# A change to a kernel

A Trainium2 kernel in raw Bass. Each change is traced through the code before it is run; then its result is given, and at the end why.

## The inputs

From the reference program:

~~~python
D_MODEL = 2048
BATCH = 1
SEQ = 256
DEPTH = 1
HEAD_DIM = 128
N_HEADS = D_MODEL // HEAD_DIM
MIX_W = N_HEADS * HEAD_DIM
A_HEADS = 3 * N_HEADS // 8
C_HEADS = N_HEADS // 4
B_HEADS = N_HEADS - A_HEADS - C_HEADS
A_W = A_HEADS * HEAD_DIM
B_W = B_HEADS * HEAD_DIM
C_W = C_HEADS * HEAD_DIM
DIL_PATTERNS = ((128, 1), (512, 4), (2048, 16))
BAND_BLK = 128
NSA_KV = 2
NSA_GROUP = B_HEADS // NSA_KV
KV_W = NSA_KV * HEAD_DIM
CMP_LEN = 32
CMP_STRIDE = 16
SLC_LEN = 64
SLC_TOPN = 8
NSA_WINDOW = 512
FORCE = 1e4
MOBA_BLK = 256
MOBA_TOPK = 3
GATHER_QBLK = 16
REL_BUCKETS = 32
REL_MAX_DIST = 1024
PEER_HEADS = 8
PEER_NKEYS = 128
PEER_EXPERTS = PEER_NKEYS * PEER_NKEYS
PEER_DQ = 256
PEER_TOPK = 16
PEER_TOKBLK = 128
PLE_DIM = 256
EPS = 1e-6
PROJ_SPLITS = (A_W, A_W, A_W, B_W, KV_W, KV_W, KV_W, KV_W, KV_W, KV_W, 3 * B_HEADS, C_W, C_W, C_W)
PROJ_COLS = sum(PROJ_SPLITS)
PROJ_BOUNDS = tuple(int(c) for c in np.cumsum(PROJ_SPLITS)[:-1])
_drawn_inputs = setup_inputs
def setup_inputs(seed: int = 0) -> dict:
    key = jax.random.key(seed)
    k = jax.random.split(key, 20)
    f32 = jnp.float32
    def nrm(kk, shape, scale):
        return jax.random.normal(kk, shape, f32) * scale
    return {
        'x': nrm(k[0], (BATCH, SEQ, D_MODEL), 1.0),
        'p': nrm(k[1], (DEPTH, BATCH, SEQ, PLE_DIM), 1.0),
        'ln_mix': 1.0 + nrm(k[2], (DEPTH, D_MODEL), 0.02),
        'w_in': nrm(k[3], (DEPTH, D_MODEL, PROJ_COLS), D_MODEL ** -0.5),
        'cmp_wk': nrm(k[4], (DEPTH, CMP_LEN, HEAD_DIM, HEAD_DIM), (CMP_LEN * HEAD_DIM) ** -0.5),
        'cmp_wv': nrm(k[5], (DEPTH, CMP_LEN, HEAD_DIM, HEAD_DIM), (CMP_LEN * HEAD_DIM) ** -0.5),
        'cmp_pos': nrm(k[6], (DEPTH, CMP_LEN, HEAD_DIM), 0.1),
        'out_norm': 1.0 + nrm(k[7], (DEPTH, MIX_W), 0.02),
        'w_out': nrm(k[8], (DEPTH, MIX_W, D_MODEL), MIX_W ** -0.5),
        'rel_bias': nrm(k[9], (REL_BUCKETS, N_HEADS), 0.5),
        'ln_ffn': 1.0 + nrm(k[10], (DEPTH, D_MODEL), 0.02),
        'peer_wq': nrm(k[11], (DEPTH, D_MODEL, PEER_HEADS * PEER_DQ), D_MODEL ** -0.5),
        'peer_keys': nrm(k[12], (DEPTH, PEER_HEADS, 2, PEER_NKEYS, PEER_DQ // 2), (PEER_DQ // 2) ** -0.5),
        'peer_u': nrm(k[13], (DEPTH, PEER_EXPERTS, D_MODEL), D_MODEL ** -0.5),
        'peer_v': nrm(k[14], (DEPTH, PEER_EXPERTS, D_MODEL), PEER_HEADS ** -0.5),
        'ln_ple': 1.0 + nrm(k[15], (DEPTH, D_MODEL), 0.02),
        'ple_gate': nrm(k[16], (DEPTH, D_MODEL, D_MODEL), D_MODEL ** -0.5),
        'ple_proj': nrm(k[17], (DEPTH, PLE_DIM, D_MODEL), PLE_DIM ** -0.5),
        'ln_final': 1.0 + nrm(k[18], (D_MODEL,), 0.02),
    }
def setup_inputs(seed=0):
    import zlib
    import numpy as np
    out = dict(_drawn_inputs(seed))
    spreads = {}
    factors = {'out_norm': 2.83, 'ln_ffn': 8.617, 'ln_ple': 64.0, 'ln_final': 8.126}
    for name, (base, spread) in spreads.items():
        noise = np.random.default_rng([zlib.crc32(name.encode()), seed]).standard_normal(out[name].shape)
        drawn = base * np.exp(spread * noise) if base else spread * noise
        out[name] = __import__('jax').numpy.asarray(drawn.astype(out[name].dtype))
    for name, factor in factors.items():
        out[name] = (out[name] * factor).astype(out[name].dtype)
    return out
~~~

## The kernel

This version passes the check below. Parts that the changes do not touch are left out, as marked.

~~~python
import math
import numpy as np
import concourse.bass as bass
from concourse import mybir
SEQ, D, HD = 256, 2048, 128
P = 128
TT = SEQ // P
KT = D // P
A_H, B_H, C_H, KV = 6, 6, 4, 2
NH = A_H + B_H + C_H
GROUP = B_H // KV
GATES = 3 * B_H
# ... lines 13 to 15 left out
PEER_H, NKEYS, TOPK = 8, 128, 16
# ... lines 17 to 28 left out
UNITS = VCC + C_H
GATE_COL = QC * P
V_UNITS = [*range(VA, VA + A_H), *range(VS, VS + KV), *range(VW, VW + KV), *range(VCC, VCC + C_H)]
CHUNK_K, CHUNK_C = 8, 256
WQ_K = 4
RING = 4
GRING = 8
SLOTS = PEER_H * TOPK
# ... lines 37 to 72 left out
class Steps:
# ... lines 74 to 83 left out
    def enter(self, turn, per_turn):
        self.before, self.per_turn = self.n, per_turn
        self.base, self.n = self.before + turn * per_turn, 0
# ... lines 87 to 89 left out
def build(nc, x, p, ln_mix, w_in, cmp_wk, cmp_wv, cmp_pos, out_norm, w_out, rel_bias, ln_ffn, peer_wq,
# ... lines 91 to 104 left out
    KB = 1024
# ... lines 106 to 109 left out
    raw = [at(f"raw{r}", (40 + 8 * r) * KB, [P, CHUNK_K, CHUNK_C]) for r in range(RING)]
# ... lines 111 to 127 left out
    wqraw = [at(f"wqraw{r}", (40 + 4 * r) * KB, [P, WQ_K, CHUNK_C]) for r in range(RING)]
    wqlo = [at(f"wqlo{r}", (40 + 4 * r) * KB, [P, WQ_K, CHUNK_C], f32r) for r in range(RING)]
# ... lines 130 to 143 left out
    early_rows = rows[:5] + [at(f"early_rows{r}", (72 + 8 * (r - 5)) * KB, [P, D]) for r in range(5, GRING)]
# ... lines 145 to 176 left out
    cand = place("cand", [P, TOPK, TOPK])
    cand2 = place("cand2", [P, TOPK, TOPK])
    pick = place("pick", [P, 2, TOPK, TOPK])
# ... lines 180 to 197 left out
    top = place("top", [P, 2, TOPK])
    topi = place("topi", [P, 2, TOPK], u32)
    topf = place("topf", [P, 2, TOPK])
    best = place("best", [P, TOPK])
    bestj = place("bestj", [P, TOPK], u32)
    bidx = place("bidx", [P, 2, TOPK], u32)
    bidxf = place("bidxf", [P, 2, TOPK])
    picked = place("picked", [P, 2, TOPK])
    row4 = place("row4", [P, TOPK])
    nbest = place("nbest", [P, 1])
    iota = place("iota", [P, NKEYS])
    expert = [place(f"expert{b}", [P, TOPK], i32) for b in range(2)]
    gsum = [place(f"gsum{b}", [P, 1]) for b in range(2)]
    gexp = [place(f"gexp{b}", [P, TOPK]) for b in range(2)]
    dots = [place(f"dots{b}", [P, TOPK]) for b in range(2)]
    gel = [place(f"gel{b}", [P, TOPK]) for b in range(2)]
# ... lines 214 to 233 left out
    norms = ["mix", "ffn", "ple", "fin"]
# ... lines 235 to 240 left out
    stages = ["in", "out", "wq", "gate"]
    landed = [sem(f"weights_landed{r}") for r in range(RING)]
# ... lines 243 to 246 left out
    NG = {"in": UNITS * P // CHUNK_C, "out": D // CHUNK_C, "wq": D // CHUNK_C, "gate": D // CHUNK_C}
    TURNS = {s: NG[s] // 2 for s in stages} | {"wq": NG["wq"]}
# ... lines 249 to 264 left out
    eaten = sem("rows_used")
    gelu_ready, peer_done = sem("gelu_ready"), sem("peer_done")
# ... lines 267 to 275 left out
    U_FETCHES = PEER_H * TT * TOPK // GRING
# ... lines 277 to 283 left out
    CALLS = calls()
# ... lines 285 to 305 left out
    def weights_of(stage):
        return {"in": w_in, "out": w_out, "wq": peer_wq, "gate": ple_gate}[stage]
    block = nc.Block()
    with block:
        @block.sync
        def _(sp):
# ... lines 312 to 314 left out
            def stream(stage, ngroups, first_group, gap, after=None):
# ... lines 316 to 319 left out
                def turn(i, peeled):
                    for r in range(RING):
                        if not peeled:
                            sp.wait_ge(lo_ready[stage], (first_group // 2 + i) * RING + r - RING + 1)
                        elif after:
                            sp.wait_ge(lo_ready[after], 2 * NG[after] - RING + r + 1)
# ... lines 326 to 332 left out
                if first_group == 0:
                    turn(0, True)
# ... lines 335 to 339 left out
                with sp.Fori(start, ngroups // 2) as i:
                    turn(i, False)
# ... lines 342 to 345 left out
            sp.wait_ge(mm_done["in"], 2 * NG["in"])
# ... lines 347 to 349 left out
            stream("out", NG["out"], 0, 0, after="in")
# ... lines 351 to 355 left out
            for g in range(NG["wq"]):
                for r in range(RING):
                    if g == 0:
                        sp.wait_ge(lo_ready["out"], 2 * NG["out"] - RING + r + 1)
                    else:
                        sp.wait_ge(mm_done["wq"], RING * (g - 1) + r + 1)
                    sp.dma_start(wqraw[r][:, :, :], wqview[:, r, :, g * CHUNK_C:(g + 1) * CHUNK_C])\
                        .then_inc(landed[r], 16)
            sp.wait_ge(norm_done["ffn"], 1 + 4 * TT)
            sp.wait_ge(mm_done["wq"], RING * NG["wq"])
# ... lines 366 to 384 left out
            stream("gate", NG["gate"], 0, 0)
# ... lines 386 to 393 left out
        def _(pool):
# ... lines 395 to 435 left out
            def unpack(s):
# ... lines 437 to 441 left out
                ps.did(pool.tensor_tensor(pick[:, :, :, :], bidxf[:, :, :, None].broadcast_to([P, 2, TOPK, TOPK]),
                                          iota[:, None, None, 0:TOPK].broadcast_to([P, 2, TOPK, TOPK]), ALU.subtract))
# ... lines 444 to 446 left out
            def look_up():
                ps.did(pool.tensor_tensor(pick[:, :, :, :], pick[:, :, :, :],
                                          topf[:, :, None, :].broadcast_to([P, 2, TOPK, TOPK]), ALU.mult))
                ps.wait_apart()
            def name_experts(s, b):
                slots = bass.ds(s * TOPK, TOPK)
# ... lines 453 to 470 left out
            def fetch(pairs, peeled, last=False):
                for b in range(2):
# ... lines 473 to 475 left out
                    for k in range(TOPK):
                        slot = k % GRING
                        if not (peeled and b == 0 and k < GRING):
                            pool.wait_ge(eaten, s * TOPK + k - GRING + 1)
                        pool.nop(nofuse=True)
                        dst = early_rows[slot] if peeled else rows[slot]
# ... lines 482 to 494 left out
            pool.wait_ge(mm_done["out"], 2 * NG["out"])
            fetch(0, True)
            pool.wait_ge(mm_done["wq"], RING * NG["wq"])
# ... lines 498 to 503 left out
            def v_fetch(i, half, first=False):
# ... lines 505 to 510 left out
                for j in range(TT * count):
                    if not first:
# ... lines 513 to 517 left out
            pool.wait_ge(eaten, PEER_STEPS * TOPK)
# ... lines 519 to 536 left out
            v_fetch(0, 0, first=True)
# ... lines 538 to 544 left out
            for g in range(NG["gate"] - 1):
# ... lines 546 to 550 left out
        def _(act):
# ... lines 552 to 561 left out
            def split_hi(stage, turn, r, peeled):
                act.wait_ge(landed[r], 16 * (TURNS_BEFORE[stage] + turn + 1))
                if not (peeled and r < 2):
                    act.wait_ge(mm_done[stage], RING * turn + r - 1)
                act.copy(whi[r % 2][:, :, :], raw[r][:, :, :]).then_inc(hi_ready[stage], 1)
            def run(stage, take, presplit=0, beside_first=None, beside=None, after_splits=None):
                def turn(i, peeled, last=False):
# ... lines 569 to 576 left out
                    if last and beside:
                        beside()
# ... lines 579 to 582 left out
                turns = NG[stage] // 2
                turn(0, True)
                with act.Fori(1, turns - 1) as i:
                    turn(i, False)
                turn(turns - 1, False, last=True)
# ... lines 588 to 655 left out
            def rows_hi(g):
                act.wait_ge(tr_done["ffn"], g + 1)
                for u in range(2):
                    k = 2 * g + u
                    act.activation(xfhi[:, k, :], bank[2 + g % 2][:, u * SEQ:(u + 1) * SEQ], ACT.Copy,
                                   scale=gaint[:, 0, k:k + 1]).then_inc(tr_hi["ffn"], 1)
            def row_squares(g):
                act.wait_ge(evac["out"], g + 1)
                if g >= 4:
                    act.wait_ge(norm_sq["ffn"], TT * (g - 3))
                cols = slice(g * CHUNK_C, (g + 1) * CHUNK_C)
                for tt in range(TT):
                    act.activation(fsq[g % 4][:, tt, :], hres[:, tt, cols], ACT.Square,
                                   accum_out=ssqs[:, tt, g:g + 1]).then_inc(norm_sq["ffn"], 1)
            def wq_hi(j):
                act.wait_ge(landed[j % RING], 16 * (TURNS_BEFORE["wq"] + j // RING + 1))
                if j == 0:
                    act.wait_ge(lo_ready["out"], 2 * NG["out"] - 1)
                if j >= 2:
                    act.wait_ge(mm_done["wq"], j - 1)
                act.copy(wqhi[j % 2][:, :, :], wqraw[j % RING][:, :, :]).then_inc(hi_ready["wq"], 1)
            def take_keys(n):
                act.wait_ge(kt_mm, n + 1)
                act.copy(keyst[:, 4 * n:4 * n + 4, :], bank[6 + n % 2][:, :].rearrange("p (a k) -> p a k", a=4))\
                    .then_inc(kt_sb, 1)
            act.wait_ge(small_sb, 3)
            for g in range(NG["out"]):
                for r in range(2):
                    if g > 0:
                        split_hi("out", g // 2, 2 * (g % 2) + r, g == 1)
                if g >= 1:
                    rows_hi(g - 1)
                    row_squares(g - 1)
            wq_hi(0)
            wq_hi(1)
            take_keys(0)
            take_keys(1)
            rows_hi(NG["out"] - 1)
            row_squares(NG["out"] - 1)
            take_keys(2)
            take_keys(3)
            def take_queries(g):
                act.wait_ge(mm_done["wq"], RING * (g + 1))
                if g >= 4:
                    act.wait_ge(sc_mm, g - 3)
                act.copy(qt[:, g % 4, :, :], bank[g % 2][:, :].rearrange("p (u t) -> p u t", u=2)).then_inc(evac["wq"], 1)
            def take_scores(g):
                act.wait_ge(sc_mm, g + 1)
                for tt in range(TT):
                    act.activation(scores[:, tt * PEER_H + g, :, :],
                                   bank[2 + g % 2][:, 2 * tt * NKEYS:2 * (tt + 1) * NKEYS].rearrange("p (c k) -> p c k", c=2),
                                   ACT.Copy, scale=rstd[:, tt:tt + 1]).then_inc(sc_sb, 1)
            def route_exp(turn, b, peeled):
                s = 2 * turn + b
                act.wait_ge(chosen, 2 * (s + 1))
                act.mul(nbest[:, :], best[:, 0:1], -1.0).then_inc(nbest_ready, 1)
                act.wait_ge(nbest_ready, s + 1)
                act.activation(gexp[b][:, :], best[:, :], ACT.Exp, bias=nbest[:, :], accum_out=gsum[b][:, :])\
                    .then_inc(gate_exp, 1)
            def step_scores(s, peeled):
                if not peeled:
                    act.wait_ge(s1_read, 4 * s)
                act.copy(s1[:, :, :], scores[:, bass.ds(s, 1), :, :].rearrange("p o c k -> p (o c) k"))\
                    .then_inc(s1_ready, 1)
            def copy_x(tt):
                act.copy(xps[tt][:, :], xn[:, tt, :]).then_inc(x_copied, 1)
            def copy_first_x():
                act.wait_ge(kt_sb, 4)
                act.wait_ge(norm_done["ffn"], 1 + 4)
                copy_x(0)
            def wq_group(g, middle=None):
                for r in range(RING):
                    if g > 0 or r >= 2:
                        wq_hi(RING * g + r)
                    if r == 1 and g >= 1:
                        take_queries(g - 1)
                    if r == 2 and g >= 1:
                        take_scores(g - 1)
                    if middle:
                        middle(r)
            def root(r):
                if r == 1:
                    act.wait_ge(norm_root["ffn"], 1)
                    act.activation(rstd[:, :], ssq[:, :], ACT.Sqrt).then_inc(norm_root["ffn"], 1)
                if r == 3:
                    act.wait_ge(norm_done["ffn"], 1)
            def first_step_scores(r):
                if r == 2:
                    act.wait_ge(sc_sb, TT)
                    step_scores(0, True)
            def first_x(r):
                if r == 1:
                    copy_first_x()
            def first_exp(r):
                if r == 0:
                    route_exp(0, 0, True)
                    act.wait_ge(sc_sb, 2 * TT)
                    step_scores(1, False)
            def second_exp(r):
                if r == 2:
                    route_exp(0, 1, False)
                    step_scores(2, False)
            wq_group(0, root)
            wq_group(1, first_step_scores)
            wq_group(2, first_x)
            wq_group(3, first_exp)
            wq_group(4)
            wq_group(5, second_exp)
            wq_group(6)
            wq_group(7)
            take_queries(NG["wq"] - 1)
            take_scores(NG["wq"] - 1)
            def gelu(turn, b):
                act.wait_ge(eaten, (2 * turn + b + 1) * TOPK)
                act.activation(gel[b][:, :], dots[b][:, :], ACT.Gelu).then_inc(gelu_ready, 1)
            gelu(0, 0)
            route_exp(1, 0, False)
            step_scores(3, False)
            gelu(0, 1)
            for k in range(PLE // P):
                act.wait_ge(pt2_mm, k + 1)
                act.copy(ptt[:, k, :], bank[2 + k][:, 0:SEQ]).then_inc(pt2_sb, 1)
            for n in range(8):
                act.wait_ge(pp_mm, n + 1)
                tt, cb = n // 4, n % 4
                act.copy(pp_made[:, tt, cb * 512:(cb + 1) * 512], bank[n % 2][:, :]).then_inc(pp_sb, 1)
            act.wait_ge(pp_sb, 8)
            act.wait_ge(sc_sb, TT * PEER_H)
            act.wait_ge(norm_done["ffn"], 1 + 4 * TT)
            copy_x(1)
            def take_spread(tt, q, m):
                act.wait_ge(spread_mm[tt], q + 1)
                act.copy(spread[:, tt, :, bass.ds(TOKB * q, TOKB)].rearrange("p i t -> p t i"),
                         bank[SPREAD_BANK[m % HOTS[tt]]][:, :].rearrange("p (t i) -> p t i", t=TOKB)).then_inc(spread_sb[tt], 1)
            def tile0_hots(q, m, peeled):
                if not (peeled and m < 2):
                    act.wait_ge(spread_mm[0], q - 1)
                h = [hot1[0][m % 2], hot2[0][m % 2]]
                for c in range(2):
                    for a in range(TOKB):
                        act.activation(h[c][:, a, :], iota[:, :], ACT.Abs, scale=-1.0,
                                       bias=tsl[0][:, c, bass.ds(TOKB * q + a, 1)]).then_inc(hot_dist, 1)
                act.wait_ge(hot_dist, 2 * TOKB * (q + 1))
                act.activation(h[1][:, :, :], h[1][:, :, :], ACT.Relu, scale=-1.0, bias=ones[:, 0:1])\
                    .then_inc(hot_unit, 1)
                act.activation(h[0][:, :, :], h[0][:, :, :], ACT.Relu, scale=-1.0, bias=ones[:, 0:1])\
                    .then_inc(hot_ready, 1)
                act.wait_ge(hot_unit, q + 1)
                for a in range(TOKB):
                    act.activation(h[1][:, a, :], h[1][:, a, :], ACT.Copy,
                                   scale=tsl[0][:, 2, bass.ds(TOKB * q + a, 1)]).then_inc(hot_ready, 1)
            def peer(i, spreading, last, first=False):
                for b in range(2):
                    if b == 0 or not last:
                        route_exp(i + b, 1 - b, False)
                    if not last:
                        step_scores(2 * i + b + 2, False)
                    if spreading:
                        q = (2 * (i - HALF) + b) * PER_STEP
                        for m in range(PER_STEP):
                            tile0_hots(q + m, m, first and b == 0)
                            if m >= 1:
                                take_spread(0, q + m - 1, m - 1)
                        take_spread(0, q + PER_STEP - 1, PER_STEP - 1)
                    gelu(i, b)
            with act.Fori(1, HALF) as i:
                peer(i, False, False)
            act.wait_ge(tsl_mm[0], 1)
            act.copy(tsl[0][:, :, :], bank[5][:, 0:3 * P].rearrange("p (a t) -> p a t", a=3)).then_inc(tsl_sb[0], 1)
            act.wait_ge(pp_out, 16)
            act.wait_ge(tsl_sb[0], 1)
            peer(HALF, True, False, first=True)
            with act.Fori(HALF + 1, PAIRS - 1) as i:
                peer(i, True, False)
            peer(PAIRS - 1, True, True)
            act.wait_ge(tsl_mm[1], 1)
            act.copy(tsl[1][:, :, :], bank[5][:, 0:3 * P].rearrange("p (a t) -> p a t", a=3)).then_inc(tsl_sb[1], 1)
            with act.Fori(0, SPREADS // 4) as i:
                for m in range(4):
                    take_spread(1, 4 * i + m, m)
            act.wait_ge(spread_sb[1], SPREADS)
            def v_halves(i, r, peeled=False):
                c = VBODY * i + r
                if not (peeled and r < 2):
                    act.wait_ge(v_lo_mm, c - 1)
                act.copy(chi[r % 2][:, :, :], spread[:, :, bass.ds(c, 1), :].rearrange("p a o t -> p a (o t)"))\
                    .then_inc(chi_ready, 1)
                act.wait_ge(v_landed[r % VRING], 16 * (VBODY // VRING * i + r // VRING + 1))
                if not (peeled and r < 2):
                    act.wait_ge(v_hi_mm, c - 1)
                act.copy(vhi[r % 2][:, :], vraw[r % VRING][:, :]).then_inc(vhi_ready, 1)
            for r in range(VBODY):
                v_halves(0, r, True)
            with act.Fori(1, V_TURNS) as i:
                for r in range(VBODY):
                    v_halves(i, r)
            for tt in range(TT):
                act.wait_ge(v_used, TT * SLOTS - TT + tt + 1)
                act.copy(hres[:, tt, VBLK * VCOL:D], v_sum[tt][:, :]).then_inc(peer_done, 1)
# ... lines 855 to 877 left out
            def sigmoid_out(group, parity):
                act.wait_ge(mm_done["gate"], 2 * group + 2)
                first = isinstance(group, int) and group == 0
                if not first:
# ... lines 882 to 886 left out
                if not first:
# ... lines 888 to 890 left out
            act.wait_ge(ple_added, NG["gate"])
            group_squares(NG["gate"] - 1)
# ... lines 893 to 895 left out
            act.wait_ge(gained, NG["gate"] - 1)
# ... lines 897 to 899 left out
        def _(dve):
            st = Steps(dve, dve_step)
            def norm_scale(name, turn):
# ... lines 903 to 909 left out
                dve.wait_ge(gain_in, 16 * (turn + 1))
                st.wait()
            def norm_piece(name, b):
                tt, cols = b // 4, slice(b % 4 * 512, (b % 4 + 1) * 512)
                dve.scalar_tensor_tensor(out=xn[:, tt, cols], in0=hres[:, tt, cols], scalar=rstd[:, tt:tt + 1],
                                         in1=gain[:, cols], op0=ALU.mult, op1=ALU.mult).then_inc(norm_done[name], 1)
# ... lines 916 to 921 left out
            def norm_and_split(name, turn):
                norm_scale(name, turn)
                for b in range(4):
                    norm_piece(name, b)
                for b in range(4):
                    norm_piece(name, 4 + b)
# ... lines 928 to 930 left out
            def run(stage, take, first_split=False, beside_first=None, beside=None):
                def split_lo(i, r):
                    dve.wait_ge(hi_ready[stage], RING * i + r + 1)
                    dve.tensor_tensor(wlo[r % 2][:, :, :], raw[r][:, :, :], whi[r % 2][:, :, :].bitcast(fp32),
                                      ALU.subtract).then_inc(lo_ready[stage], 1)
                def turn(i, peeled, last=False):
# ... lines 937 to 943 left out
                    if last and beside:
                        beside()
# ... lines 946 to 951 left out
                turns = NG[stage] // 2
                turn(0, True)
                with dve.Fori(1, turns - 1) as i:
                    turn(i, False)
                turn(turns - 1, False, last=True)
# ... lines 957 to 1025 left out
            def scale_heads(n, first, end):
                for h in range(first, end):
# ... lines 1028 to 1084 left out
            def out_lo(j):
                dve.wait_ge(hi_ready["out"], j + 1)
                dve.tensor_tensor(wlo[j % 2][:, :, :], raw[j % RING][:, :, :], whi[j % 2][:, :, :].bitcast(fp32),
                                  ALU.subtract).then_inc(lo_ready["out"], 1)
            def rows_lo(g):
                dve.wait_ge(tr_hi["ffn"], 2 * (g + 1))
                for u in range(2):
                    k = 2 * g + u
                    dve.scalar_tensor_tensor(out=xflo[:, k, :], in0=bank[2 + g % 2][:, u * SEQ:(u + 1) * SEQ],
                                             scalar=gaint[:, 0, k:k + 1], in1=xfhi[:, k, :].bitcast(fp32),
                                             op0=ALU.mult, op1=ALU.subtract).then_inc(tr_lo["ffn"], 1)
            def wq_lo(j):
                dve.wait_ge(hi_ready["wq"], j + 1)
                dve.tensor_tensor(wqlo[j % RING][:, :, :], wqraw[j % RING][:, :, :], wqhi[j % 2][:, :, :].bitcast(fp32),
                                  ALU.subtract).then_inc(lo_ready["wq"], 1)
            for g in range(NG["out"]):
# ... lines 1101 to 1106 left out
            wq_lo(0)
            wq_lo(1)
            add_mixer(NG["out"] - 1, 1)
            rows_lo(NG["out"] - 1)
# ... lines 1111 to 1127 left out
            def pairs_of_keys():
                st.wait_apart()
                for c in range(2):
                    st.did(dve.max_index(topi[:, c, 8:16], top[:, c, 8:16], s2[:, c, :]))
                st.did(dve.tensor_tensor(cand[:, :, :], top[:, 0, :, None].broadcast_to([P, TOPK, TOPK]),
                                         top[:, 1, None, :].broadcast_to([P, TOPK, TOPK]), ALU.add))
            c1 = cand[:, :, :].rearrange("p a b -> p (a b)")
            c2 = cand2[:, :, :].rearrange("p a b -> p (a b)")
            def best_pairs(s, peeled):
                st.wait_apart()
                if not peeled:
                    dve.wait_ge(gate_exp, s)
                    dve.nop(nofuse=True)
                st.did(dve.max(best[:, 0:8], c1))
            def next_pairs():
                st.wait_apart()
                st.did(dve.max_index(bestj[:, 0:8], best[:, 0:8], c1))
                st.did(dve.match_replace(c2, best[:, 0:8], c1, TAKEN))
                st.wait_apart()
                st.did(dve.max(best[:, 8:16], c2))
            def all_pairs():
                st.wait_apart()
                st.did(dve.max_index(bestj[:, 8:16], best[:, 8:16], c2))
            def split_pairs(s):
                st.wait()
                dve.tensor_scalar(bidx[:, 0, :], bestj[:, :], 4, None, ALU.logical_shift_right).then_inc(chosen, 1)
                dve.tensor_scalar(bidx[:, 1, :], bestj[:, :], TOPK - 1, None, ALU.bitwise_and).then_inc(chosen, 1)
            ROUTE_STEPS = 2 + 2 + 3 + 1 + 3 + 1
            def tile1_hots(i, m, peeled):
                q = 4 * i + m
                if not peeled:
                    dve.wait_ge(spread_mm[1], q - 3)
                if m % 2:
                    dve.tensor_tensor(hot1[1][m][:, :, :], iota[:, None, :].broadcast_to([P, TOKB, NKEYS]),
                                      tsl[1][:, 0, bass.ds(TOKB * q, TOKB)][:, :, None]
                                      .broadcast_to([P, TOKB, NKEYS]), ALU.is_equal).then_inc(hot2_ready, 1)
                for a in range(TOKB):
                    t = TOKB * q + a
                    dve.tensor_scalar(hot2[1][m][:, a, :], iota[:, :], tsl[1][:, 1, bass.ds(t, 1)],
                                      tsl[1][:, 2, bass.ds(t, 1)], ALU.is_equal, ALU.mult).then_inc(hot2_ready, 1)
            def coefficients(s, b):
                dve.wait_ge(gate_exp, s + 1)
                st.did(dve.reciprocal(gsum[b][:, :], gsum[b][:, :]))
                st.wait()
                dve.wait_ge(gelu_ready, s + 1)
                dve.scalar_tensor_tensor(out=slot_coef[:, bass.ds(s * TOPK, TOPK)], in0=gel[b][:, :],
                                         scalar=gsum[b][:, :], in1=gexp[b][:, :], op0=ALU.mult, op1=ALU.mult)\
                    .then_inc(coef_ready, 1)
            def peer_step(turn, b, tt, first=False, last=False, ring=rows, beside=None):
                s = 2 * turn + b
                for k in range(TOPK):
                    dve.wait_ge(fetched[k % GRING], (s * (TOPK // GRING) + k // GRING + 1) * 16)
                    r = ring[k % GRING]
                    dve.scalar_tensor_tensor(out=r[:, :], in0=r[:, :], scalar=1.0, in1=xps[tt][:, :], op0=ALU.mult,
                                             op1=ALU.mult, accum_out=dots[b][:, k:k + 1]).then_inc(eaten, 1)
                    if k == 4 and not first:
                        coefficients(s - 1, 1 - b)
                    if not last:
                        if k == 0:
                            best_keys(s + 1, False)
                        if k == 1:
                            next_keys()
                            all_keys(s + 1)
                        if k == 2:
                            pairs_of_keys()
                            best_pairs(s + 1, False)
                        if k == 3:
                            next_pairs()
                        if k == 4:
                            all_pairs()
                        if k == 5:
                            split_pairs(s + 1)
                    if beside:
                        beside(k)
            STEP_WORK = ROUTE_STEPS + 1
            dve.wait_ge(norm_sq["ffn"], TT * NG["out"])
            st.did(dve.tensor_reduce(ssq[:, :], ssqs[:, :, :], AX.X, ALU.add))
            st.wait()
            dve.tensor_scalar(ssq[:, :], ssq[:, :], 1.0 / D, EPS, ALU.mult, ALU.add).then_inc(norm_root["ffn"], 1)
            wq_lo(2)
            dve.wait_ge(norm_root["ffn"], 2)
            dve.reciprocal(rstd[:, :], rstd[:, :]).then_inc(norm_done["ffn"], 1)
# ... lines 1210 to 1237 stand in the diff
                    peer_step(i, b, 0)
            st.leave(HALF - 1)
            dve.wait_ge(x_copied, TT)
            with dve.Fori(HALF, PAIRS - 1) as i:
                st.enter(i - HALF, 2 * STEP_WORK)
                for b in range(2):
                    peer_step(i, b, 1)
            st.leave(PAIRS - 1 - HALF)
            peer_step(PAIRS - 1, 0, 1)
            peer_step(PAIRS - 1, 1, 1, last=True)
            coefficients(PEER_STEPS - 1, 1)
            dve.wait_ge(tsl_sb[1], 1)
            for m in range(4):
                tile1_hots(0, m, True)
            with dve.Fori(1, SPREADS // 4) as i:
                for m in range(4):
                    tile1_hots(i, m, False)
            dve.wait_ge(spread_sb[1], SPREADS)
            for tt in range(TT):
                dve.tensor_copy(v_sum[tt][:, :], hres[:, tt, VBLK * VCOL:D]).then_inc(v_sums_set, 1)
            dve.wait_ge(v_sums_set, TT)
            def use_v_row(i, r, tt, peeled):
                n = TT * r + tt
                dve.wait_ge(fetched[n % VROWS], 16 * (U_FETCHES + TT * VBODY // VROWS * i + n // VROWS + 1))
                if not (peeled and r == 0):
                    dve.wait_ge(v_used, TT * VBODY * i + n - TT + 1)
                dve.scalar_tensor_tensor(out=v_sum[tt][:, :], in0=vrow[n % VROWS][:, :],
                                         scalar=slot_coef[:, bass.ds(VBODY * i + r + tt * SLOTS, 1)],
                                         in1=v_sum[tt][:, :], op0=ALU.mult, op1=ALU.add).then_inc(v_used, 1)
            def v_lows(i, r, peeled=False):
                c = VBODY * i + r
                dve.wait_ge(chi_ready, c + 1)
                if not (peeled and r < 2):
                    dve.wait_ge(v_hi_mm, c - 1)
                dve.tensor_tensor(clo[r % 2][:, :, :], spread[:, :, bass.ds(c, 1), :].rearrange("p a o t -> p a (o t)"),
                                  chi[r % 2][:, :, :].bitcast(fp32), ALU.subtract).then_inc(clo_ready, 1)
                use_v_row(i, r, 0, peeled)
                dve.wait_ge(vhi_ready, c + 1)
                dve.tensor_tensor(vlo[r % VRING][:, :], vraw[r % VRING][:, :], vhi[r % 2][:, :].bitcast(fp32),
                                  ALU.subtract).then_inc(vlo_ready, 1)
                use_v_row(i, r, 1, peeled)
            for r in range(VBODY):
                v_lows(0, r, True)
            with dve.Fori(1, V_TURNS) as i:
                for r in range(VBODY):
                    v_lows(i, r)
            for n, b in enumerate(reversed(range(VBLK))):
                for tt in range(TT):
                    dve.wait_ge(v_final, TT * n + tt + 1)
                    cols = hres[:, tt, b * VCOL:(b + 1) * VCOL]
                    dve.tensor_tensor(cols, cols, bank[tt * VBLK + b][:, :], ALU.add).then_inc(sums_added, 1)
            dve.wait_ge(small_sb, 3)
            for n, blk in enumerate(T_BLOCKS):
                for j in range(2):
                    for u in range(2):
                        k = 4 * blk + 2 * j + u
                        dve.wait_ge(tr_hi["ple"], 4 * n + 2 * j + 2)
                        dve.scalar_tensor_tensor(out=xtlo[:, k, :], in0=bank[T_BANKS[n % 2][j]][:, u * SEQ:(u + 1) * SEQ],
                                                 scalar=gaint[:, 1, k:k + 1], in1=xthi[:, k, :].bitcast(fp32),
                                                 op0=ALU.mult, op1=ALU.subtract).then_inc(tr_lo["ple"], 1)
            def ple_root():
                dve.wait_ge(norm_sq["ple"], TT)
                dve.tensor_scalar(ssq[:, :], ssq[:, :], 1.0 / D, EPS, ALU.mult, ALU.add).then_inc(norm_root["ple"], 1)
                dve.wait_ge(norm_root["ple"], 2)
                dve.reciprocal(rstd[:, :], rstd[:, :]).then_inc(norm_done["ple"], 1)
            def add_ple(group, parity):
                dve.wait_ge(evac["gate"], TT * group + TT)
                cols = bass.ds(group * CHUNK_C, CHUNK_C)
                g = sig[parity][:, :].rearrange("p (t c) -> p t c", t=TT)
                st.did(dve.tensor_tensor(g, g, pp[:, :, cols], ALU.mult))
                st.wait()
                dve.tensor_tensor(hres[:, :, cols], hres[:, :, cols], g, ALU.add).then_inc(ple_added, 1)
            def run_gate():
                stage = "gate"
                def split_lo(i, r):
                    dve.wait_ge(hi_ready[stage], RING * i + r + 1)
                    dve.tensor_tensor(wlo[r % 2][:, :, :], raw[r][:, :, :], whi[r % 2][:, :, :].bitcast(fp32),
                                      ALU.subtract).then_inc(lo_ready[stage], 1)
                dve.wait_ge(lo_ready[stage], 1)
                split_lo(0, 1)
# ... lines 1318 to 1321 left out
                with dve.Fori(1, NG[stage] // 2) as i:
# ... lines 1323 to 1329 left out
                st.leave(NG[stage] // 2 - 1)
                add_ple(NG[stage] - 1, 1)
            dve.wait_ge(pp_in, 16)
            run_gate()
            dve.wait_ge(ple_sq, TT * NG["gate"])
# ... lines 1335 to 1340 left out
            dve.wait_ge(gained, NG["gate"] - 1)
# ... lines 1342 to 1348 left out
        def _(pe):
# ... lines 1350 to 1360 left out
            def chunk(stage, i, r, peeled):
                feature_major = stage in ("in", "wq")
                acc = bank[r // 2]
                pe.wait_ge(lo_ready[stage], RING * i + r + 1)
# ... lines 1365 to 1386 left out
            def run(stage, before_last=None):
                for r in range(RING):
                    chunk(stage, 0, r, True)
                with pe.Fori(1, NG[stage] // 2 - 1) as i:
                    for r in range(RING):
# ... lines 1392 to 1394 left out
                for r in range(RING):
                    chunk(stage, NG[stage] // 2 - 1, r, False)
# ... lines 1397 to 1413 left out
            pe.wait_ge(evac["in"], NG["in"])
# ... lines 1415 to 1462 left out
            def values(c):
                _, _, v, _, h, kind, _, first, final = CALLS[c]
# ... lines 1465 to 1468 left out
                if first and n >= 2:
                    pe.wait_ge(s_ot, n - 1)
                dst, pt = bank[6 + n % 2], pts[c % 2]
                if kind == "full":
                    pe.matmul(dst[:, 0:SEQ], pr[:, v, 0:P], pt[:, 0:SEQ], start=first, stop=False,
# ... lines 1474 to 1526 left out
            def transpose_rows(g):
                pe.wait_ge(evac["out"], g + 1)
                if g >= 2:
                    pe.wait_ge(tr_lo["ffn"], 2 * (g - 1))
# ... lines 1531 to 1535 left out
                last.then_inc(tr_done["ffn"], 1)
            for g in range(NG["out"]):
# ... lines 1538 to 1542 left out
            for n in range(4):
# ... lines 1544 to 1548 left out
                if n == 1:
                    transpose_rows(NG["out"] - 1)
            def key_scores(g):
                pe.wait_ge(evac["wq"], g + 1)
# ... lines 1553 to 1562 left out
            for g in range(NG["wq"]):
                acc = bank[g % 2]
                for r in range(RING):
                    pe.wait_ge(lo_ready["wq"], RING * g + r + 1)
                    if g == 0:
                        pe.wait_ge(tr_lo["ffn"], WQ_K * (r + 1))
                    if g == 0 and r == 0:
                        pe.wait_ge(evac["out"], NG["out"])
                    if g >= 2 and r == 0:
                        pe.wait_ge(evac["wq"], g - 1)
# ... lines 1573 to 1580 left out
                    last.then_inc(mm_done["wq"], 1)
                    if r == 0 and g >= 1:
                        key_scores(g - 1)
            key_scores(NG["wq"] - 1)
# ... lines 1585 to 1628 left out
            def v_products(i, r, first=False, final=False):
                c = VBODY * i + r
                pe.wait_ge(vhi_ready, c + 1)
                for x in (chi[r % 2], clo[r % 2]):
                    if x is clo[r % 2]:
                        pe.wait_ge(clo_ready, c + 1)
                    for tt in range(TT):
                        for b in range(VBLK):
                            last = pe.matmul(bank[tt * VBLK + b][:, :], x[:, tt, :],
                                             vhi[r % 2][:, b * VCOL:(b + 1) * VCOL],
                                             start=first and x is chi[0], stop=False, skip_group_check=True)
# ... lines 1640 to 1648 left out
            for r in range(VBODY):
                v_products(0, r, first=r == 0)
# ... lines 1651 to 1700 left out
~~~

## The check

Each version is built for the chip and then run in the instruction-level simulator with its race detector on. The run must end, and the outputs must be finite and agree with the reference within bounds. A version can fail by a data race, a semaphore race, a deadlock, NaN or inf, wrong values, a read of memory that it has not written, or a refusal by the build. The simulator fills memory that was never written with NaN and refuses most reads of bytes that still belong to an earlier tile.

## Change 1, to the kernel above

~~~diff
--- before.py
+++ after.py
@@ -1210,28 +1210,34 @@
             wq_lo(3)
             dve.wait_ge(norm_done["ffn"], 1)
             dve.wait_ge(gain_in, 32)
-            for tt in range(TT):
-                wq_lo(4 + tt)
-                for b in range(4):
-                    norm_piece("ffn", 4 * tt + b)
-            wq_lo(6)
+            wq_lo(4)
+            wq_lo(5)
             best_keys(0, True)
-            wq_lo(7)
             next_keys()
             all_keys(0)
-            wq_lo(8)
+            wq_lo(6)
             pairs_of_keys()
             best_pairs(0, True)
-            wq_lo(9)
             next_pairs()
-            wq_lo(10)
             all_pairs()
             split_pairs(0)
-            for j in range(11, 16):
+            wq_lo(7)
+            for b in range(4):
+                norm_piece("ffn", b)
+            for j in range(8, 12):
+                wq_lo(j)
+                norm_piece("ffn", j - 4)
+            for j in range(12, 16):
                 wq_lo(j)
             dve.wait_ge(x_copied, 1)
-            peer_step(0, 0, 0, first=True, ring=early_rows, beside=lambda k: wq_lo(16 + k))
-            peer_step(0, 1, 0, ring=early_rows)
+            def beside_dots(first, every):
+                def work(k):
+                    j = first + k // every
+                    if (k + 1) % every == 0 and j < RING * NG["wq"]:
+                        wq_lo(j)
+                return work
+            peer_step(0, 0, 0, first=True, ring=early_rows, beside=beside_dots(16, 2))
+            peer_step(0, 1, 0, ring=early_rows, beside=beside_dots(24, 1))
             with dve.Fori(1, HALF) as i:
                 st.enter(i - 1, 2 * STEP_WORK)
                 for b in range(2):
~~~

### Trace

1. Hunk, line by line.
 - The DVE prologue drops the loop over `TT` that paired `wq_lo(4 + tt)` with four `norm_piece` calls each.
 - Routing for step 0 (`best_keys(0, True)` to `split_pairs(0)`) now comes before any norm piece, with `wq_lo(4)`, `wq_lo(5)` ahead and `wq_lo(6)` inside. It touches s1, top, cand, cand2, best, bestj, bidx, `chosen`.
 - After it come `wq_lo(7)`, norm pieces 0 to 3, then `wq_lo(8..11)` each followed by piece 4 to 7, then `wq_lo(12..15)`. They touch xn, `norm_done["ffn"]`, wqlo and `lo_ready["wq"]`.
 - The new helper `beside_dots` replaces the lambda. Step (0,0) gets `beside_dots(16, 2)`; step (0,1), which had no extra work, gets `beside_dots(24, 1)`.

2. Coverage of splits. `RING * NG["wq"]` is 4 × 8 = 32, so j must run 0 to 31 once each, in order. The prologue gives 0 to 15. With first=16, every=2, the call fires at odd k: k=1 gives 16, k=3 gives 17, k=7 gives 19, k=15 gives 23. With first=24, every=1, k=0 gives 24, k=3 gives 27, k=7 gives 31; at k=8, j=32 is refused by the bound. Every chunk is covered once, in order, so `lo_ready["wq"]` counts still name chunks. The norm pieces are 0..3 and then j-4 for j=8..11, which is 4..7: eight pieces, as before.

3. Can routing of step 0 start with only splits 0 to 5 issued? ACT in group 1 does `wq_hi(4)`, then `wq_hi(5)` (`mm_done` ≥ 4, split 3), `take_queries(0)` (`mm_done` ≥ 4), then `wq_hi(6)` (`mm_done` ≥ 5, split 4), `take_scores(0)` and `step_scores(0, True)`. `key_scores(0)` on PE follows chunk 4 and needs `evac["wq"]` ≥ 1. All of that rests on split 4 at most, so s1 arrives. The body of `best_keys` is left out; its s1 wait can be satisfied.

4. Does the later `norm_done` block ACT in a ring? `copy_first_x` sits in group 2 at r=1, after `wq_hi(9)` (`mm_done` ≥ 8, split 7) and `take_queries(1)` (`mm_done` ≥ 8). It waits `norm_done["ffn"]` ≥ 5. DVE issues pieces 0 to 3 right after `wq_lo(7)`, needing nothing further from ACT, so the count reaches 1 + 4 = 5. Next `wq_lo(8)` needs `hi_ready` ≥ 9 and `wq_lo(9)` needs 10, both ahead of `copy_first_x` on ACT. `wq_lo(10)` needs `wq_hi(10)`, behind the copy, whose wait is already met. No ring there.

5. Group 3. `first_exp` after `wq_hi(12)` waits `chosen` ≥ 2, given by `split_pairs(0)` before `wq_lo(7)`. `wq_lo(13)` needs `wq_hi(13)`, reached once `first_exp` passes. `x_copied` ≥ 1 comes from group 2. Operands of the norm pieces are unchanged: rstd is guarded by `dve.wait_ge(norm_done["ffn"], 1)` and gain by `gain_in` ≥ 32, both still above them. The second x copy waits 1 + 4 * TT = 9, still the total.

6. Step (0,0) of the dot products. At k=0 `best_keys(1)` needs ACT's `step_scores(1)`, which is in group 3 r=0: its conditions, `sc_sb` ≥ 4 and `s1_read` ≥ 4, rest on scores 0 and 1 and routing 0. At k=2 `best_pairs(1)` waits `gate_exp` ≥ 1, from `route_exp(0, 0)`. At k=5 `split_pairs(1)` brings `chosen` to 4, which `second_exp` needs in group 5 after `wq_hi(22)`. `wq_hi(22)` needs `mm_done` ≥ 21, split 20, issued at k=9. Splits 22 and 23 follow at k=13 and k=15; `wq_hi(23)` comes after `second_exp`, already satisfied. `coefficients` is skipped since first is True. The step ends with splits 0 to 23 issued and eaten at 16.

7. Pool's side. For b=0, k ≥ 8, it waits eaten ≥ k - 7, met as DVE proceeds. For b=1 it needs experts from `chosen` = 4, then `early_rows` slots as eaten grows past 16. `early_rows` serves both steps (0,0) and (0,1); `pool.wait_ge(mm_done["wq"], RING * NG["wq"])` stands between it and the ordinary rows. That wait needs split 31, which sits at k=7 of step (0,1).

8. Step (0,1) by hand. It is called without first, so first is False. s = 1.
 - k=0: dot, `best_keys(2)`, `wq_lo(24)`. `step_scores(2)` is in `second_exp`, available. `wq_hi(24)` needs `mm_done` ≥ 23, split 22: done.
 - k=1: `wq_lo(25)`. k=2: `best_pairs(2)` waits `gate_exp` ≥ 2, from `route_exp(0, 1)` in group 5; then `wq_lo(26)`. k=3: `wq_lo(27)`.
 - k=4: the dot, then `if k == 4 and not first: coefficients(s - 1, 1 - b)` is `coefficients(0, 0)`, before `beside(4)`, which would issue `wq_lo(28)`.

9. What does `coefficients(0, 0)` wait on? `dve.wait_ge(gate_exp, 1)` passes. Then `dve.wait_ge(gelu_ready, s + 1)` asks for `gelu_ready` ≥ 1. The printed increment is in `gelu`, whose first call is `gelu(0, 0)`. On ACT that call stands after `wq_group(7)`, `take_queries(NG["wq"] - 1)` and `take_scores(NG["wq"] - 1)`.

10. How far does ACT get with splits 0 to 27 done? `wq_hi(28)` waits `mm_done["wq"]` ≥ 27 and passes. `wq_hi(29)` waits ≥ 28; chunk 27 has split 27, so it passes. `take_queries(6)` waits ≥ 28 and passes. `wq_hi(30)` waits ≥ 29. The 29th increment is chunk j=28, and PE sits on `pe.wait_ge(lo_ready["wq"], RING * g + r + 1)` with g=7, r=0: 29. That increment comes only from `wq_lo(28)`, behind DVE's wait on `gelu_ready`.

11. Is there an escape? The ScalarE and VectorE queues are strict FIFO by the Trainium skill's TensorE page (engine queue depths), and a wait on either engine's stream holds what is behind it. DVE waits for ACT's `gelu(0, 0)`; ACT waits for PE's chunk 28; PE waits for DVE's `wq_lo(28)`. All three counts are data-independent. In the old order splits 16 to 31 were all issued within step (0,0), ahead of the first `coefficients`, so the ring could not form; it is the move to step (0,1) that closes it. Pool and SP then stop too, on eaten and on `mm_done`.

12. Remaining places. Could a race come earlier? wqlo shares addresses with wqraw of the same r; split order and SP's refill wait on `mm_done` are unchanged. `beside_dots` adds no operand. The aliases of xn are not printed, but the ffn pieces only move later within DVE's stream, and their reader in group 2 waits on their count. Nothing printed gives a fault before the ring.

13. Weighing: the cycle DVE → ACT → PE → DVE at k=4 of step (0,1) is certain on every schedule. The forecast is that the run stops there, with `gelu_ready` at 0 and `lo_ready["wq"]` at 28.

Verdict before the run: it deadlocks (chance of passing: 2 in 100).

### Result

The version deadlocked.

~~~text
DeadlockException: Deadlock detected!
simulate(): machine quiescent with 9 timeline(s) still parked — deadlock:
  Core 0: ACT waits for PE, PE waits for DVE, DVE waits for ACT.
  The program has branches, so an instruction said to be still to come may never run.
  Core 0: ACT is stuck at I-2454 (TensorCopy, kernel.py:676): wq_products (Sem143) is 28 and must be >= 29. PE I-9219 (Matmult, kernel.py:1585) would add 1, but comes 24 instructions after I-9195, where PE is stuck; 3 more instructions would add to it.
  Core 0: PE is stuck at I-9195 (EventSemaphore, just before kernel.py:1585): wq_wlo (Sem139) is 28 and must be >= 29. DVE I-4995 (TensorTensor, kernel.py:1098) would add 1, but comes 3 instructions after I-4990, where DVE is stuck; 3 more instructions would add to it.
  Core 0: DVE is stuck at I-4990 (TensorScalarPtr, kernel.py:1173): gelu_ready (Sem204) is 0 and must be >= 1. ACT I-2468 (Activation, kernel.py:770) would add 1, but comes 10 instructions after I-2454, where ACT is stuck; 9 more instructions would add to it.
  Core 0: PL is stuck at I-861 (EventSemaphore, just before kernel.py:482): rows_used (Sem203) is 21 and must be >= 22. DVE I-4997 (TensorScalarPtr, kernel.py:1181) would add 1, but comes 4 instructions after I-4990, where DVE is stuck; 106 more instructions would add to it.
  Core 0: SP is stu
~~~

## Trying a fix

Steps 8 to 10 found this ring: wq_wlo and wq_products stop at 28, gelu_ready at 0. The line with `beside_dots(24, 1)` sets it off. Splits 28 to 31 must precede `coefficients(0, 0)`, so k=0 to 3 take two each. The message's SP line is cut.

~~~diff
--- before.py
+++ after.py
@@ -1238,5 +1238,9 @@
                 return work
             peer_step(0, 0, 0, first=True, ring=early_rows, beside=beside_dots(16, 2))
-            peer_step(0, 1, 0, ring=early_rows, beside=beside_dots(24, 1))
+            def last_splits(k):
+                if k < 4:
+                    wq_lo(24 + 2 * k)
+                    wq_lo(25 + 2 * k)
+            peer_step(0, 1, 0, ring=early_rows, beside=last_splits)
             with dve.Fori(1, HALF) as i:
                 st.enter(i - 1, 2 * STEP_WORK)
~~~

k=3 now issues `wq_lo(30)` and `wq_lo(31)`, so PE can finish all 32 chunks and ACT can reach `gelu(0, 0)` before DVE waits at k=4. Each split j needs `wq_hi(j)`, which rests on split j-2, issued earlier; `second_exp` is already behind. No operand or count total changes. The risk left is an alias or a race further on that the deadlock hid, in lines left out; it looks small. Chance of passing: 88 in 100.

The patched version passed the check.

The run confirms that the deadlock is gone and that the fault the forecast feared does not show; it was not run on a chip. The patch cures the ring and keeps eight splits in step (0,1), but gives up one split per row there. "must precede" holds only for the printed order: `gelu(0, 0)` waits for just `eaten` ≥ 16, so by the printed waits it could also be moved ahead of `wq_hi(30)`.

## Why change 1 failed

The rule comes from the code and the message: each engine's stream stops at its unmet wait, so work behind a wait cannot help to meet it. Before the change, `beside=lambda k: wq_lo(16 + k)` issued splits 16 to 31 inside step (0,0), where `first=True` skips `coefficients`. A chip would hang too (not run): the hang page of the Trainium skill names unsatisfiable semaphore waits as a cause.

The trace in hindsight. The forecast was right, by the real cause; steps 8 to 10 decided it. Step 7 is false in "slots as eaten grows past 16": for s=1 the wait `s * TOPK + k - GRING + 1` begins at 9 and ends at 24, so the first eight slots need no count past 16. It also rested on left-out lines for the expert names. Step 3 leaned on `best_keys`, whose body is left out. The first result settles the doubts of steps 3 to 6 about an earlier ring: DVE passed routing 0 and step (0,0). The patched version's pass shows that, in the patched order, the ring hid no second fault from the check.

To carry over. When a producer's work is spread from one loop step into a later one, list every wait that the later step adds ahead of it (here `coefficients`, skipped only under `first`), and check that the engine meeting that wait does not first need the work still to be issued.
